# A change to a kernel

A Trainium2 kernel in raw Bass. Each change is traced through the code before it is run; then its result is given, and at the end why.

## The inputs

From the reference program:

~~~python
D_MODEL = 1024
BATCH = 1
SEQ = 256
DEPTH = 1
N_MIXERS = 2
EPS = 1e-5
CONV_WIDTH = 31
CONF_INNER = D_MODEL
SSM_EXPAND = 2
D_INNER = SSM_EXPAND * D_MODEL
SSM_HEAD_DIM = 64
SSM_HEADS = D_INNER // SSM_HEAD_DIM
SSM_GROUPS = 8
SSM_STATE = 128
SSM_CONV = 4
SSD_CHUNK = 128
SSM_CONV_DIM = D_INNER + 2 * SSM_GROUPS * SSM_STATE
SSM_IN_WIDTH = 2 * D_INNER + 2 * SSM_GROUPS * SSM_STATE + SSM_HEADS
N_EXPERTS = 32
TOP_K = 4
D_FF = D_MODEL
SWIGLU_LIMIT = 7.0
SWIGLU_ALPHA = 1.702
MOE_BLOCK = 256
kernel_name = 'hybrid_conformer_mamba2_moe_adaln'
~~~

The reference program's inputs, by name, type and shape:

~~~text
x: float32 [1, 256, 1024]
c: float32 [1, 1024]
ada_w: float32 [1, 1024, 6144]
ada_b: float32 [1, 6144]
mix_norm_g: float32 [1, 1024]
ffn_norm_g: float32 [1, 1024]
conf_pw1_w: float32 [1, 1024, 2048]
conf_pw1_b: float32 [1, 2048]
conf_dw_w: float32 [1, 31, 1024]
conf_dw_b: float32 [1, 1024]
conf_ln_g: float32 [1, 1024]
conf_ln_b: float32 [1, 1024]
conf_pw2_w: float32 [1, 1024, 1024]
conf_pw2_b: float32 [1, 1024]
ssm_in_w: float32 [0, 1024, 6176]
ssm_conv_w: float32 [0, 4, 4096]
ssm_conv_b: float32 [0, 4096]
ssm_dt_bias: float32 [0, 32]
ssm_a_log: float32 [0, 32]
ssm_d: float32 [0, 32]
ssm_norm_g: float32 [0, 2048]
ssm_out_w: float32 [0, 2048, 1024]
router_w: float32 [1, 1024, 32]
router_b: float32 [1, 32]
exp_w1: float32 [1, 32, 1024, 2048]
exp_b1: float32 [1, 32, 2048]
exp_w2: float32 [1, 32, 1024, 1024]
exp_b2: float32 [1, 32, 1024]
final_norm_g: float32 [1024]
~~~

## The kernel

This version passes the check below. Parts that the changes do not touch are left out, as marked.

~~~python
from contextlib import ExitStack
import concourse.bass as bass
from concourse import mybir
F32 = mybir.dt.float32
BF16 = mybir.dt.bfloat16
I32 = mybir.dt.int32
U32 = mybir.dt.uint32
ALU = mybir.AluOpType
ACT = mybir.ActivationFunctionType
AX = mybir.AxisListType
P = 128
EPS = 1e-5
LIMIT = 7.0
ALPHA = 1.702
TOP_K = 4
NARROW = 64
# ... lines 17 to 25 stand in the diff
    E = router_w.shape[2]
    F = exp_w2.shape[2]
    TAPS = dw_w.shape[1]
    PAD = TAPS - 1
    KT = D // P
    TT = T // P
    H = F // 2
    EXTRA = 8
    NCH = 12
    GROUPS = 3
    stream = [("ada", k) for k in range(KT)]
    for t in range(KT):
        stream += [("pw1", t)]
    stream += [("ada", KT + k) for k in range(2 * KT)]
    stream += [("pw2", q) for q in range(4)]
    number = {what: n for n, what in enumerate(stream)}
    CH_EXP = len(stream)
    assert E == 32 and T == 2 * WIDE and D == 1024 and NCH == RING and CH_EXP % RING == 0
    ctx = ExitStack()
    with ctx:
        def sb(name, shape, dt=F32):
# ... lines 47 to 71 stand in the diff
            xT[:, 4 + 2 * n:6 + 2 * n, :].rearrange("p k s -> p (k s)") for n in range(2)]
        glu = sb("glu", [P, 2, T])
        gate4 = glu[:, 0, :].rearrange("p (t r e) -> p t r e", t=TT, r=4)
        gateT4 = glu[:, 1, :]
        onehot = sb("onehot", [P, 2, TT, P])
        onehotT = sb("onehotT", [P, 2, TT, P])
# ... lines 78 to 91 stand in the diff
        cwide = sb("cwide", [P, KT, 32])
        modcol = sb("modcol", [P, GROUPS, 16])
        a1 = sb("a1", [P, KT])
        a2 = sb("a2", [P, KT])
        g1b = sb("g1b", [P, KT])
        b1s = sb("b1s", [3 * E, 2 * F], BF16)
        b1f = sb("b1f", [E, 2 * F])[:, :]
        b2f = sb("b2f", [P, H])
        g2half = sb("g2half", [P, H])
        g2full = sb("g2full", [P, D])
        rw = sb("rw", [P, KT, E])
        rb = sb("rb", [E, 1])
        ident = sb("ident", [P, P])
        mean_of = sb("mean_of", [P, P])
        ones_bf = sb("ones_bf", [P, P], BF16)
        before = sb("before", [P, P], BF16)
# ... lines 108 to 111 left out
        eps = sb("eps", [P, 1])
# ... lines 113 to 136 left out
        fin = sb("fin", [P, TT])
# ... lines 138 to 142 left out
        bank = [ctx.enter_context(nc.psum_tensor(f"bank{n}", [P, 512], F32)) for n in range(8)]
        S_PS = [bank[6:8], bank[4:6]]
        s_x, s_vec, s_dw, s_b1 = sem("x_in"), sem("vec_in"), sem("dw_in"), sem("b1_in")
        s_rw, s_g2b, s_fng, s_out = sem("rw_in"), sem("late_in"), sem("fng_in"), sem("out_done")
        landed = [sem(f"landed{n}") for n in range(RING)]
        used = sem("chunks_used")
        s_const, s_const_v = sem("const_ready"), sem("const_v_ready")
        p_vec, p_dw, p_x, v_vec, v_dw = sem("vec_turned"), sem("dw_turned"), sem("x_turned"), sem("vcol_ready"), sem("dwcol_ready")
        v_xa, v_xv, s_sq, p_st, s_root, s_rstd = (sem(n) for n in
# ... lines 152 to 160 stand in the diff
        p_h2, s_hi, s_rest, s_mid, s_lo = sem("h2_turned"), sem("h_hi"), sem("h_rest"), sem("h_mid"), sem("h_lo")
        s_negm, s_prob, s_mask, p_pos, s_tab = sem("negmax_ready"), sem("prob_ready"), sem("mask_ready"), sem("pos_done"), sem("tables_ready")
        s_h2v, s_lov, s_gate, p_gT, s_gT, p_g2, s_b2g, p_b2, p_x2, s_x2c = (sem(n) for n in
            ("h2_ready_dve", "h_lo_dve", "gate_ready", "gate_turned", "gateT_ready", "g2_spread", "b2g_ready", "b2_done", "x2_turned", "x2_copied"))
        dve = sem("vector_steps")
        pool_s = sem("gpsimd_steps")
        sel_ready, xg_done, xg_ready, oT_done, oT_ready = (sem(n) for n in
            ("select_ready", "gathered", "xg_ready", "onehot_turned", "onehotT_ready"))
        g_clamped, sig_ready, act_ready, aT_done, aT_ready = (sem(n) for n in
            ("g_clamped", "sigmoid_ready", "act_ready", "act_turned", "actT_ready"))
        y_ready, sc_done, acc_done, u_clamped, mid_act = (sem(n) for n in
            ("y_ready", "scattered", "accumulated", "u_clamped", "glu_product"))
        x_sp, x_sel = sem("extra_experts"), sem("extra_selected")
        s_sum, s_ssq, s_fr, s_fin, s_ff = sem("sum_ready"), sem("sumsq_ready"), sem("final_root"), sem("final_scaled"), sem("final_rstd")
        block = ctx.enter_context(nc.Block())
        C0, MG, FG, PB1, DB, LG, LB, PB2, AB = 0, 8, 16, 24, 40, 48, 56, 64, 72
        def w_slot(n):
            return ring[:, n % RING, :]
        def chunk_in(n):
            return landed[n % RING], 16 * (n // RING + 1)
# ... lines 181 to 183 left out
        def either(eng, is_wide, emit):
            with eng.If(is_wide > 0):
                emit(True)
            with eng.Else():
# ... lines 188 to 209 stand in the diff
                if n >= RING:
                    sp.wait_ge(used, n - RING + 1)
                dst = w_slot(n)
                if what == "ada":
                    src = ada_w[0, (k % KT) * P:(k % KT + 1) * P, k // KT * 2048:(k // KT + 1) * 2048]
                elif what == "pw1":
                    dst = dst.rearrange("p (h k n) -> p h k n", h=2, k=KT)
                    src = pw1_v[:, :, :, k * P:(k + 1) * P]
                else:
                    dst = dst.rearrange("p (k n) -> p k n", k=KT)
# ... lines 220 to 225 stand in the diff
                                     exp_b2[0, :, g // 2 * H:(g // 2 + 1) * H]).then_inc(s_g2b, 16)
            w1_rows = exp_w1[0].rearrange("e (k p) n -> e k p n", p=P)
            w2_rows = exp_w2[0].rearrange("e (q a p) n -> e q p a n", p=P, a=2)
            def expert(i, e):
                for q in range(NCH):
                    sp.wait_ge(used, i * NCH + (CH_EXP + q - RING + 1))
                    if q < KT:
                        dst = w_slot(q)
                        src = w1_rows[bass.ds(e, 1), q, :, :].rearrange("e p n -> (e p) n")
                    else:
                        dst = w_slot(q).rearrange("p (a n) -> p a n", a=2)
                        src = w2_rows[bass.ds(e, 1), q - KT, :, :, :].rearrange("e p a n -> (e p) a n")
                    sp.dma_start(dst, src).then_inc(landed[q], 16)
            with sp.Fori(0, E) as e:
                expert(e, e)
            sp.wait_ge(s_tab, 1)
            more = sp.value_load(extras[0:1, 0:1], min_val=0, max_val=EXTRA)
            with sp.If(more > 0):
                sp.wait_ge(x_sp, 1)
                with sp.Fori(0, more) as i:
                    e = sp.value_load(eidx[0:1, bass.ds(i, 1)], min_val=0, max_val=E - 1)
                    expert(i + E, e)
            for t in range(TT):
                sp.wait_ge(s_fin, t + 1)
                sp.dma_start(out[0, t * P:(t + 1) * P, :], acc[:, t, :]).then_inc(s_out, 16)
            sp.wait_ge(s_out, 16 * TT)
        @block.gpsimd
        def _(pool):
            n = [0]
# ... lines 255 to 261 stand in the diff
            pool.wait_ge(pool_s, 3)
            pool.affine_select(out=ident[:, :], in_=ident[:, :], compare_op=ALU.not_equal, fill=1.0,
                               base=0, pattern=[[-1, P]], channel_multiplier=1).then_inc(s_const, 1)
# ... lines 265 to 269 left out
            pool.iota(iota_w[:, :, :], pattern=[[WIDE, 2], [1, WIDE]], base=0, channel_multiplier=0,
                      allow_small_or_imprecise_dtypes=True).then_inc(s_const, 1)
            pool.iota(iota_n[:, :, :], pattern=[[0, 2], [1, NARROW]], base=0, channel_multiplier=0,
# ... lines 273 to 288 stand in the diff
                pool.tensor_tensor(hsplit[:, 2, t, d0:d0 + 512], rest[b], hsplit[:, 1, t, d0:d0 + 512],
                                   ALU.subtract).then_inc(s_lo, 1)
        @block.scalar
        def _(a):
            n = [0]
            def step(ins):
# ... lines 295 to 300 stand in the diff
            a.activation(cact[:, :], vcol[:, C0:C0 + KT], ACT.Silu).then_inc(s_cact, 1)
            for b in range(2):
                a.wait_ge(p_x, b + 1)
                a.activation(xT[:, 2 * b:2 * b + 2, :], bank[2 + b][:, :].rearrange("p (k s) -> p k s", k=2),
                             ACT.Copy).then_inc(v_xa, 1)
            def squares(lo, hi, src):
                return a.activation(scratch[:, lo:hi, :], src[:, lo:hi, :], ACT.Square)
            a.wait_ge(v_xa, 2)
            squares(0, 4, xT).then_inc(s_sq, 1)
            a.wait_ge(v_xv, 2)
            squares(4, 8, xT).then_inc(s_sq, 1)
            def sqrt(k, b):
                a.wait_ge(p_st, k)
                a.wait_ge(s_const_v, 1)
                a.activation(root, bank[b][:, 0:T], ACT.Sqrt, bias=eps[:, 0:1]).then_inc(s_root, 1)
            sqrt(1, 6)
            def modrow_out(g):
# ... lines 318 to 367 stand in the diff
                             bias=vcol[:, LB + k:LB + k + 1]).then_inc(s_silu, 1)
            modrow_out(2)
            for m in range(KT):
                a.wait_ge(p_pw2, m // 2 + 1) if m % 2 == 0 else a.wait_ge(used, number["pw2", m // 2] + 1)
# ... lines 372 to 375 left out
                a.activation(glu[:, m % 2, :], bank[1 + m % 4][:, 0:T], ACT.Identity,
                             scale=modcol[:, 1, m:m + 1], bias=g1b[:, m:m + 1]).then_inc(s_y2, 1)
                if m >= 1:
                    a.wait_ge(s_x2, m)
# ... lines 380 to 386 stand in the diff
                             bias=modcol[:, 1, 8 + k:9 + k]).then_inc(s_h2, 1)
            for b in range(4):
                t, d0 = b // 2, (b % 2) * 512
                a.wait_ge(p_x2, b + 1)
                a.activation(acc[:, t, d0:d0 + 512], bank[1 + b][:, :], ACT.Copy).then_inc(s_x2c, 1)
            a.dma_start(fng, final_g.partition_broadcast(P)).then_inc(s_fng, 16)
            def high(b):
                t, d0 = b // 2, (b % 2) * 512
                a.wait_ge(p_h2, b + 1)
                a.activation(hsplit[:, 0, t, d0:d0 + 512], bank[1 + b][:, :], ACT.Copy).then_inc(s_hi, 1)
# ... lines 397 to 400 left out
            for b in range(4):
                t, d0 = b // 2, (b % 2) * 512
                a.wait_ge(s_rest, b + 1)
                a.activation(hsplit[:, 1, t, d0:d0 + 512], rest[b], ACT.Copy).then_inc(s_mid, 1)
            a.wait_ge(s_negm, 1)
            for t in range(TT):
                a.activation(prob[:, t, :], top[:, t, 0:TOP_K], ACT.Exp, bias=negm[:, t:t + 1],
                             accum_out=psum4[:, t:t + 1]).then_inc(s_prob, 1)
            def xg_out(cnt, b, w):
                a.wait_ge(xg_done, cnt)
                if w:
                    a.activation(xg[:, b, 0:4, :], bank[4][:, :].rearrange("p (k s) -> p k s", k=4), ACT.Copy)
                    a.activation(xg[:, b, 4:8, :], bank[5][:, :].rearrange("p (k s) -> p k s", k=4),
                                 ACT.Copy).then_inc(xg_ready, 1)
                else:
                    a.activation(xg[:, b, :, 0:NARROW], bank[4][:, :].rearrange("p (k s) -> p k s", k=KT),
                                 ACT.Copy).then_inc(xg_ready, 1)
            def oT_out(cnt, b):
                a.wait_ge(oT_done, cnt)
                a.activation(onehotT[:, b, :, :], bank[6][:, 0:TT * P].rearrange("p (t s) -> p t s", t=TT),
                             ACT.Copy).then_inc(oT_ready, 1)
            def sigmoids(i2, w):
                c = H if w else H // 2
                for h in range(2):
                    a.wait_ge(g_clamped, i2 + (h + 1))
                    a.activation(act[:, h * c:(h + 1) * c], g_lim[h][:, 0:c], ACT.Sigmoid,
                                 scale=ALPHA).then_inc(sig_ready, 1)
            def actT_out(i2, w):
                q = 4 if w else 2
                for h in range(2):
                    a.wait_ge(aT_done, i2 + (h + 1))
                    a.activation(actT[:, q * h:q * h + q, :],
                                 bank[5 - h][:, 0:q * P].rearrange("p (q s) -> p q s", q=q),
                                 ACT.Copy).then_inc(aT_ready, 1)
# ... lines 435 to 456 left out
            for t in range(TT):
                a.wait_ge(s_sum, 1)
                a.activation(ring[:, t, 0:D], acc[:, t, :], ACT.Square, accum_out=ssq[:, t:t + 1]).then_inc(s_ssq, 1)
            for t in range(TT):
                a.wait_ge(s_ssq, t + 1)
                a.activation(fin[:, t:t + 1], ssq[:, t:t + 1], ACT.Sqrt, scale=1.0 / D,
                             bias=eps[:, 0:1]).then_inc(s_fr, 1)
        @block.vector
        def _(v):
            n = [0]
            def step(ins):
                n[0] += 1
                ins.then_inc(dve, 1)
                return n[0]
            def link(ins):
                v.wait_ge(dve, step(ins))
            step(v.memset(ones_bf[:, :], 1.0))
            step(v.memset(mean_of[:, :], 1.0 / D))
# ... lines 475 to 481 stand in the diff
            v.wait_ge(dve, n[0])
            v.wait_ge(s_const_v, 1)
# ... lines 484 to 491 stand in the diff
                              bank[4 + b][:, :].rearrange("p (k s) -> p k s", k=2)).then_inc(v_xv, 1)
            v.wait_ge(s_cact, 1)
            v.tensor_copy(cwide[:, :, :], cact[:, :].unsqueeze(2).to_broadcast([P, KT, 32])).then_inc(s_cwide, 1)
            def rstd_out(k):
                v.wait_ge(s_root, k)
                v.reciprocal(rstd, root).then_inc(s_rstd, 1)
                v.wait_ge(s_rstd, k)
            def over_tiles(ap, k):
                return ap.unsqueeze(1).to_broadcast([P, k, T])
            rstd_out(1)
# ... lines 502 to 518 stand in the diff
                v.tensor_tensor(modcol[:, g, :].rearrange("p (j q) -> p j q", j=4), turned,
                                vcol[:, AB + 16 * g:AB + 16 * g + 16].rearrange("p (j q) -> p j q", j=4),
                                ALU.add).then_inc(s_mod, 1)
                v.wait_ge(s_mod, g + 1)
            v.wait_ge(v_vec, 1)
            modulation(0)
            link(v.scalar_tensor_tensor(out=a1[:, :], in0=modcol[:, 0, 8:16], scalar=1.0, in1=vcol[:, MG:MG + KT],
                                        op0=ALU.add, op1=ALU.mult))
# ... lines 527 to 579 stand in the diff
            v.wait_ge(p_g2, 1)
            v.wait_ge(s_g2b, 16 * 5)
            for r in range(2):
                step(v.tensor_tensor(g2full[:, r * H:(r + 1) * H], bank[6 + r][:, :],
                                     g2full[:, r * H:(r + 1) * H], ALU.add))
# ... lines 585 to 590 stand in the diff
            v.wait_ge(s_x2, KT)
            rstd_out(3)
            for q in range(5):
                if q < 4:
                    v.tensor_tensor(hT[:, 2 * q:2 * q + 2, :], xT[:, 2 * q:2 * q + 2, :],
                                    over_tiles(rstd, 2), ALU.mult).then_inc(s_n2, 1)
                if q:
                    k = 2 * q - 1
                    v.wait_ge(s_n2, q)
                    v.tensor_scalar(hT[:, k, :], hT[:, k, :], a2[:, k:k + 1], modcol[:, 1, 8 + k:9 + k],
                                    ALU.mult, ALU.add).then_inc(s_h2v, 1)
            v.wait_ge(s_n2, 4)
            step(v.memset(onehotT[:, 1, :, :], 0.0))
            v.wait_ge(dve, n[0])
            v.tensor_tensor(b2g, b2f[:, :], g2half[:, :], ALU.mult).then_inc(s_b2g, 1)
            v.wait_ge(p_log, 1)
            v.wait_ge(s_rw, 32)
            v.tensor_scalar(logT[:, :], bank[6][0:E, 0:T], rb[:, 0:1], None, ALU.add).then_inc(s_logT, 1)
            v.wait_ge(p_log2, 1)
            link(v.tensor_copy(logit[:, :, :], bank[7][:, 0:TT * E].rearrange("p (t e) -> p t e", t=TT)))
# ... lines 611 to 613 left out
            v.tensor_scalar(negm[:, :], top[:, :, 0], -1.0, None, ALU.mult).then_inc(s_negm, 1)
# ... lines 615 to 629 left out
            def low(b):
                t, d0 = b // 2, (b % 2) * 512
                v.wait_ge(s_mid, b + 1)
                v.tensor_tensor(hsplit[:, 2, t, d0:d0 + 512], rest[b], hsplit[:, 1, t, d0:d0 + 512],
                                ALU.subtract).then_inc(s_lov, 1)
# ... lines 635 to 694 left out
            def activations(i2, w):
# ... lines 696 to 705 left out
                for h in range(2):
                    v.wait_ge(mid_act, i2 + (h + 1))
                    v.wait_ge(sig_ready, i2 + (h + 1))
                    v.tensor_tensor(act[:, h * c:(h + 1) * c], act[:, h * c:(h + 1) * c], u_lim[h][:, 0:c],
                                    ALU.mult).then_inc(act_ready, 1)
            def y_out(w):
                if w:
                    v.tensor_tensor(ysb[:, 0, :], bank[2][:, :], g2full[:, 0:H], ALU.mult)
                    v.tensor_tensor(ysb[:, 1, :], bank[3][:, :], g2full[:, H:], ALU.mult).then_inc(y_ready, 1)
                else:
                    v.tensor_tensor(ysb[:, 0, :], bank[2][:, :], g2half[:, :], ALU.mult).then_inc(y_ready, 1)
            def item(it, j, ws):
                i, i2 = it * UNROLL, it * (2 * UNROLL) + 2 * j
                ch = it * (UNROLL * NCH) + (CH_EXP + NCH * j)
                def select_next(w):
                    v.wait_ge(used, ch - 4)
# ... lines 722 to 725 left out
                def middle(w):
                    v.wait_ge(used, ch + KT)
                    activations(i2, w)
                    v.wait_ge(used, ch + NCH)
# ... lines 730 to 734 left out
            v.tensor_scalar(eidx[:, :], order[0:1, :], -1.0, float(E), ALU.mult, ALU.add).then_inc(x_sp, 1)
# ... lines 736 to 749 left out
            with v.If(more > 0):
                with v.Fori(0, more) as i:
# ... lines 752 to 754 left out
                    v.wait_ge(used, i * NCH + (CH_EXP + E * NCH + KT))
                    activations(i * 2 + 2 * E, True)
                    v.wait_ge(used, i * NCH + (CH_EXP + E * NCH + NCH))
# ... lines 758 to 761 left out
                    v.tensor_copy(most[:, :], eps[:, :]).then_inc(x_sel, 1)
# ... lines 763 to 765 left out
            v.tensor_copy(frstd[:, 0:1], eps[:, :]).then_inc(s_sum, 1)
            v.wait_ge(s_fng, 16)
            for t in range(TT):
                v.wait_ge(s_fr, t + 1)
                v.reciprocal(frstd[:, t:t + 1], fin[:, t:t + 1]).then_inc(s_ff, 1)
                v.wait_ge(s_ff, t + 1)
                v.scalar_tensor_tensor(out=acc[:, t, :], in0=acc[:, t, :], scalar=frstd[:, t:t + 1], in1=fng,
                                       op0=ALU.mult, op1=ALU.mult).then_inc(s_fin, 1)
        @block.tensor
        def _(pe):
            mm, tr = pe.matmul, pe.transpose
# ... lines 777 to 786 stand in the diff
                    ins = tr(bank[2 + k // 2][:, (k % 2) * T + t * P:(k % 2) * T + (t + 1) * P],
                             acc[:, t, k * P:(k + 1) * P], ident[:, :])
                if k % 2:
                    ins.then_inc(p_x, 1)
            def mean(b, src, k):
                return mm(bank[b][:, 0:T], mean_of[:, :], src[:, k, :], start=(k == 0), stop=(k == KT - 1))
            pe.wait_ge(s_const_v, 1)
            for k in range(KT):
                if k % 4 == 0:
                    pe.wait_ge(s_sq, k // 4 + 1)
                ins = mean(6, scratch, k)
            ins.then_inc(p_st, 1)
            def ada(kk):
# ... lines 800 to 809 stand in the diff
                pe.wait_ge(s_row, g + 1)
                if g:
                    pe.wait_ge(s_mod, g)
# ... lines 813 to 838 stand in the diff
                    for k in range(KT):
                        if t == 0 and h == 0:
                            pe.wait_ge(s_h, k + 1)
                        ins = mm(bank[1 + t % 2][:, h * T:(h + 1) * T], w[:, h, k, :], hT[:, k, :],
                                 start=(k == 0), stop=(k == KT - 1))
# ... lines 844 to 890 stand in the diff
                t, d0 = b // 2, (b % 2) * 4
                for k in range(4):
                    ins = tr(bank[1 + b][:, k * P:(k + 1) * P], xT[:, d0 + k, t * P:(t + 1) * P], ident[:, :])
                ins.then_inc(p_x2, 1)
            pe.wait_ge(s_rw, 32)
            for k in range(KT):
                pe.wait_ge(s_h2v if k % 2 else s_h2, k // 2 + 1)
                ins = mm(bank[6][0:E, 0:T], rw[:, k, :], hT[:, k, :], start=(k == 0), stop=(k == KT - 1))
            ins.then_inc(p_log, 1)
            pe.wait_ge(s_logT, 1)
            for t in range(TT):
                ins = tr(bank[7][:, t * E:(t + 1) * E], logT[:, t * P:(t + 1) * P], ident[0:E, 0:E])
            ins.then_inc(p_log2, 1)
            for b in range(4):
                t, d0 = b // 2, (b % 2) * 4
                pe.wait_ge(s_x2c, b + 1)
                for k in range(4):
                    ins = tr(bank[1 + b][:, k * P:(k + 1) * P], hT[:, d0 + k, t * P:(t + 1) * P], ident[:, :])
# ... lines 909 to 915 left out
            mm(pos[:, 2 * E:3 * E], ones_bf[:, :], mask_bf[:, 1, :], start=False, stop=True).then_inc(p_pos, 1)
# ... lines 917 to 942 left out
            def up_bias(b, w):
                for n in range(2):
                    for h in range(2):
                        m, dst = (WIDE, bank[2 * h + n][:, :]) if w else (NARROW, bank[n][64 * h:64 * h + 64, :])
                        mm(dst, bias_of[:, b, 0:m], b1s[:, n * F + h * H:n * F + (h + 1) * H],
                           start=True, stop=False)
            def up(i, b, w, ks):
                for k in ks:
                    wk = arrived(i, k)
                    for n in range(2):
                        for h in range(2):
                            m, dst = (WIDE, bank[2 * h + n][:, :]) if w else (NARROW, bank[n][64 * h:64 * h + 64, :])
# ... lines 955 to 957 left out
            def down(i, i2, w):
# ... lines 959 to 966 left out
                for f in range(KT):
# ... lines 968 to 970 left out
                    for r in range(2):
                        if w:
                            dst, lhsT = bank[2 + r][:, :], actT[:, f, :]
                        else:
                            dst, lhsT = bank[2][64 * r:64 * r + 64, :], actT[:, f % 4, 64 * (f // 4):64 * (f // 4) + 64]
# ... lines 976 to 1065 left out
~~~

## The check

Each version is built for the chip and then run in the instruction-level simulator with its race detector on. The run must end, and the outputs must be finite and agree with the reference within bounds. A version can fail by a data race, a semaphore race, a deadlock, NaN or inf, wrong values, a read of memory that it has not written, or a refusal by the build. The simulator fills memory that was never written with NaN and refuses most reads of bytes that still belong to an earlier tile.

## Change 1, to the kernel above

~~~diff
--- before.py
+++ after.py
@@ -17,9 +17,8 @@
 WIDE = 128
 RING = 12
 UNROLL = 2
-PE_TAPS, PE_TAPS_LAST = 3, 9
-POOL_TAPS, POOL_TAPS_LAST = 12, 10
-DIAGS = PE_TAPS + PE_TAPS_LAST
+SHIFTS = 4
+BLK = 32
 def build_trunk(nc, x, c, ada_w, ada_b, mix_g, ffn_g, pw1_w, pw1_b, dw_w, dw_b, ln_g, ln_b,
                 pw2_w, pw2_b, router_w, router_b, exp_w1, exp_b1, exp_w2, exp_b2, final_g, out):
     T, D = x.shape[1], x.shape[2]
@@ -47,25 +46,20 @@
             return ctx.enter_context(nc.sbuf_tensor(name, shape, dt))
         def sem(name):
             return ctx.enter_context(nc.semaphore(name))
-        def share(t):
-            on_pe = PE_TAPS_LAST if t == KT - 1 else PE_TAPS
-            return on_pe, on_pe + (POOL_TAPS_LAST if t == KT - 1 else POOL_TAPS)
-        diags_to = [sum(share(u)[0] for u in range(t + 1)) for t in range(KT)]
-        def pairs(t):
-            return (share(t)[1] - share(t)[0]) // 2
-        pairs_to = [sum(pairs(u) for u in range(t + 1)) for t in range(KT)]
         ring = sb("ring", [P, RING, 2048])
         xT = sb("xT", [P, KT, T])
         hT = sb("hT", [P, KT, T])
         acc = sb("acc", [P, TT, D])
-        arena = sb("arena", [P, KT * (PAD + T) + KT * T])
-        upad = arena[:, 0:KT * (PAD + T)].rearrange("p (k s) -> p k s", k=KT)
-        conv = arena[:, KT * (PAD + T):].rearrange("p (k s) -> p k s", k=KT)
+        STEPS = (TAPS + SHIFTS - 1) // SHIFTS
+        NB = P // BLK
+        UW = T + STEPS * SHIFTS
+        arena = sb("arena", [P, 2 * NB * UW + KT * T])
+        ushift = arena[:, 0:2 * NB * UW].rearrange("p (b g s) -> p b g s", b=2, g=NB)
+        conv = arena[:, 2 * NB * UW:].rearrange("p (k s) -> p k s", k=KT)
         hsplit = arena[:, 0:3 * TT * D // 2].bitcast(BF16).rearrange("p (a t d) -> p a t d", a=3, t=TT)
         scratch = sb("scratch", [P, KT, T])
         flat = scratch[:, :, :].rearrange("p k s -> p (k s)")
-        diag = flat[:, 0:DIAGS * P].rearrange("p (n c) -> p n c", n=DIAGS)
-        convb = flat[:, DIAGS * P:DIAGS * P + T]
+        taps_w = flat.rearrange("p (b q g c) -> p b q g c", b=2, q=STEPS, g=NB)
         g_lim, u_lim = ([flat[:, (2 * n + h) * H:(2 * n + h + 1) * H] for h in range(2)] for n in range(2))
         b2g = flat[:, 0:H]
         rest = [flat[:, H:2 * H], flat[:, 3 * H:4 * H]] + [
@@ -78,14 +72,17 @@
         vrow = onehot[:, 0, 0, :]
         root, rstd = (onehotT[:, n, :, :].rearrange("p t c -> p (t c)") for n in range(2))
         vcol = sb("vcol", [P, 120])
-        dwcol = sb("dwcol", [P, KT * TAPS])
+        wcol = sb("wcol", [P, 2, STEPS, 16])
+        eye = sb("eye", [P, BLK])
         xg = sb("xg", [P, 2, KT, WIDE])
-        dwrow = xg[:, :, :, :].rearrange("p a k s -> p (a k s)")[0:TAPS, 0:D]
+        xgflat = xg[:, :, :, :].rearrange("p a k s -> p (a k s)")
+        dwrow = xgflat[:, 0:2 * P].rearrange("p (h j c) -> p h j c", h=2, j=SHIFTS)
         act = sb("act", [P, F])
         actT = sb("actT", [P, 8, P])
-        poolsum, products = (xg[:, 1 - n, :, :].rearrange("p (b n a) s -> p b n (a s)", b=2, n=2) for n in range(2))
-        def pair(n):
-            return products[:, n % 2, :, :]
+        ubuf = act[:, 0:2 * T].rearrange("p (b s) -> p b s", b=2)
+        csq = act[:, 2 * T:4 * T].rearrange("p (b s) -> p b s", b=2)
+        lnvar = actT[:, 4:6, :].rearrange("p q c -> p (q c)")
+        stat = onehot[:, :, :, :].rearrange("p b t c -> p (b t c)")
         modrow = actT[:, 0:4, :].rearrange("p q c -> p (q c)")
         ysb = sb("ysb", [P, 2, H])
         cact = sb("cact", [P, KT])
@@ -152,9 +149,11 @@
             ("xT_by_act", "xT_by_dve", "squares_ready", "stat_ready", "root_ready", "rstd_ready"))
         s_cact, s_cwide, s_b1f, s_acc_free = sem("cact_ready"), sem("cwide_ready"), sem("b1_split"), sem("acc_free")
         s_row, p_row, s_mod, s_h = sem("modrow_ready"), sem("modrow_turned"), sem("mod_ready"), sem("h_ready")
-        s_glu, s_u, s_diag, p_taps, g_taps, s_prod, g_added = (sem(n) for n in
-            ("glu_ready", "u_ready", "diag_ready", "pe_taps_done", "pool_taps_done", "product_ready", "product_added"))
-        s_conv, s_cent, s_silu = sem("conv_ready"), sem("centred"), sem("silu_ready")
+        s_glu, s_u, s_sv, s_sa, s_tapw, p_taps, s_pad = (sem(n) for n in
+            ("glu_ready", "u_ready", "u_shifted_by_dve", "u_shifted_by_act", "tap_weights_ready", "pe_taps_done", "pads_zeroed"))
+        s_conv, s_csq, s_stat, s_m2, s_var = (sem(n) for n in
+            ("conv_ready", "conv_squared", "sums_ready", "mean_squared", "variance_ready"))
+        s_cent, s_silu, s_eye = sem("centred"), sem("silu_ready"), sem("eye_ready")
         s_nrm = sem("ln_normed")
         p_pw2, s_y2, s_x2, s_n2, s_h2 = sem("pw2_done"), sem("y_scaled"), sem("x2_ready"), sem("x2_normed"), sem("h2_ready")
         p_log, s_logT, p_log2, s_logit = sem("logitsT_done"), sem("logT_ready"), sem("logits_done"), sem("logit_ready")
@@ -188,22 +187,7 @@
                 emit(False)
         @block.sync
         def _(sp):
-            def row(v, at, k):
-                sp.dma_start(vrow[at:at + k, :], v.rearrange("(r b) -> r b", b=P)).then_inc(s_vec, 16)
             sp.dma_start(acc[:, :, :], x[0].rearrange("(t p) d -> p t d", p=P)).then_inc(s_x, 16)
-            row(c[0], C0, 8)
-            row(mix_g[0], MG, 8)
-            row(ffn_g[0], FG, 8)
-            row(pw1_b[0], PB1, 16)
-            row(dw_b[0], DB, 8)
-            row(ln_g[0], LG, 8)
-            row(ln_b[0], LB, 8)
-            row(pw2_b[0], PB2, 8)
-            row(ada_b[0], AB, 48)
-            sp.dma_start(dwrow, dw_w[0]).then_inc(s_dw, 16)
-            sp.dma_start(rw[:, :, :], router_w[0].rearrange("(k p) e -> p k e", p=P)).then_inc(s_rw, 16)
-            sp.dma_start(b1f, exp_b1[0]).then_inc(s_b1, 16)
-            sp.dma_start(rb[:, :], router_b[0].rearrange("(e a) -> e a", a=1)).then_inc(s_rw, 16)
             pw1_v = pw1_w[0].rearrange("(k p) (h n) -> p h k n", p=P, h=2)
             pw2_v = pw2_w[0].rearrange("(k p) n -> p k n", p=P)
             for n, (what, k) in enumerate(stream):
@@ -220,6 +204,9 @@
                     src = pw2_v[:, :, k * 256:(k + 1) * 256]
                 sp.dma_start(dst, src).then_inc(landed[n % RING], 16)
                 if n == RING - 1:
+                    sp.dma_start(rw[:, :, :], router_w[0].rearrange("(k p) e -> p k e", p=P)).then_inc(s_rw, 16)
+                    sp.dma_start(rb[:, :], router_b[0].rearrange("(e a) -> e a", a=1)).then_inc(s_rw, 16)
+                    sp.dma_start(b1f, exp_b1[0]).then_inc(s_b1, 16)
                     sp.dma_start(g2full[:, :], ada_b[0, 5 * D:6 * D].partition_broadcast(P)).then_inc(s_g2b, 16)
                     for g in range(4):
                         sp.dma_start(b2f[g * E:(g + 1) * E, :],
@@ -255,7 +242,7 @@
             def step(ins):
                 n[0] += 1
                 ins.then_inc(pool_s, 1)
-            added = [0]
+            pool.memset(dwrow, 0.0).then_inc(s_pad, 1)
             step(pool.memset(ident[:, :], 0.0))
             step(pool.memset(pick[:, :, :], 0.0))
             step(pool.memset(before[:, :], 1.0))
@@ -273,16 +260,7 @@
                       allow_small_or_imprecise_dtypes=True).then_inc(s_const, 1)
             pool.iota(iota_e[:, :], pattern=[[1, E]], base=0, channel_multiplier=0,
                       allow_small_or_imprecise_dtypes=True).then_inc(s_const, 1)
-            for t in range(KT):
-                sums = poolsum[:, t % 2, :, :]
-                for m in range(1, pairs(t)):
-                    pool.wait_ge(s_prod, 2 * (pairs_to[t] - (pairs(t) - 1 - m)))
-                    if m > 1:
-                        pool.wait_ge(g_added, added[0])
-                    pool.tensor_tensor(sums, sums, pair(added[0]), ALU.add).then_inc(g_added, 1)
-                    added[0] += 1
-                pool.wait_ge(g_added, added[0])
-                pool.tensor_tensor(sums[:, 0, :], sums[:, 0, :], sums[:, 1, :], ALU.add).then_inc(g_taps, 1)
+            pool.memset(ushift, 0.0).then_inc(s_pad, 1)
             for b in (0, 2):
                 t, d0 = b // 2, (b % 2) * 512
                 pool.wait_ge(s_mid, b + 1)
@@ -295,6 +273,24 @@
                 n[0] += 1
                 ins.then_inc(act_s, 1)
                 return n[0]
+            def row(v, at, k):
+                a.dma_start(vrow[at:at + k, :], v.rearrange("(r b) -> r b", b=P)).then_inc(s_vec, 16)
+            row(c[0], C0, 8)
+            row(mix_g[0], MG, 8)
+            row(ffn_g[0], FG, 8)
+            row(pw1_b[0], PB1, 16)
+            row(dw_b[0], DB, 8)
+            row(ln_g[0], LG, 8)
+            row(ln_b[0], LB, 8)
+            row(pw2_b[0], PB2, 8)
+            row(ada_b[0], AB, 48)
+            a.wait_ge(s_pad, 1)
+            for q in range(STEPS):
+                there = min(SHIFTS, TAPS - SHIFTS * q)
+                for h in range(2):
+                    a.dma_start(dwrow[16 * q:16 * q + 16, h, 0:there, :],
+                                dw_w[0, SHIFTS * q:SHIFTS * q + there, h * 512:(h + 1) * 512].rearrange(
+                                    "j (g c) -> g j c", c=BLK)).then_inc(s_dw, 16)
             a.wait_ge(p_vec, 1)
             a.activation(vcol[:, :], bank[0][:, 0:120], ACT.Copy).then_inc(v_vec, 1)
             a.wait_ge(v_vec, 1)
@@ -318,50 +314,41 @@
                 a.wait_ge(used, number["ada", g * KT + KT - 1] + 1)
                 if g:
                     a.wait_ge(p_row, g)
-                a.activation(modrow, bank[7][:, :], ACT.Copy).then_inc(s_row, 1)
+                a.activation(modrow, bank[7 - g % 2][:, :], ACT.Copy).then_inc(s_row, 1)
             modrow_out(0)
-            def diagonals(t):
+            def shifts_act(t):
+                a.wait_ge(s_u, t + 1)
                 if t >= 2:
                     a.wait_ge(p_taps, t - 1)
-                for m in range(share(t)[0]):
-                    s = (t % 2) * PE_TAPS + m
-                    a.activation(diag[:, s, :], ident[:, :], ACT.Copy,
-                                 scale=dwcol[:, t * TAPS + m:t * TAPS + m + 1]).then_inc(s_diag, 1)
-            made = [0]
-            def tap_products(t):
-                a.wait_ge(s_u, t + 1)
+                for j, g in ((2, 2), (2, 3), (3, 0), (3, 1), (3, 2), (3, 3)):
+                    ins = a.activation(ushift[BLK * j:BLK * j + BLK, t % 2, g, PAD - j:PAD - j + T],
+                                       ubuf[BLK * g:BLK * g + BLK, t % 2, :], ACT.Copy)
+                ins.then_inc(s_sa, 1)
+            def conv_out(t):
+                a.wait_ge(p_taps, t + 1)
+                a.activation(conv[:, t, :], bank[3 + t % 2][:, 0:T], ACT.Identity,
+                             bias=vcol[:, DB + t:DB + t + 1]).then_inc(s_conv, 1)
                 if t >= 2:
-                    a.wait_ge(s_conv, t - 1)
-                lo, hi = share(t)
-                for m in range(lo, hi, 2):
-                    if m == lo:
-                        dst = poolsum[:, t % 2, :, :]
-                    else:
-                        if made[0] >= 2:
-                            a.wait_ge(g_added, made[0] - 1)
-                        dst = pair(made[0])
-                        made[0] += 1
-                    for n in range(2):
-                        a.activation(dst[:, n, :], upad[:, t, m + n:m + n + T], ACT.Copy,
-                                     scale=dwcol[:, t * TAPS + m + n:t * TAPS + m + n + 1]).then_inc(s_prod, 1)
-            a.wait_ge(v_dw, 1)
-            a.wait_ge(s_b1f, 5)
-            diagonals(0)
+                    a.wait_ge(s_stat, t - 1)
+                a.activation(csq[:, t % 2, :], bank[3 + t % 2][:, 0:T], ACT.Square,
+                             bias=vcol[:, DB + t:DB + t + 1]).then_inc(s_csq, 1)
+            a.wait_ge(s_pad, 2)
             for t in range(KT):
                 a.wait_ge(used, number["pw1", t] + 1)
                 if t >= 2:
                     a.wait_ge(s_u, t - 1)
                 a.activation(glu[:, t % 2, :], bank[1 + t % 2][:, T:2 * T], ACT.Sigmoid,
                              bias=vcol[:, PB1 + 8 + t:PB1 + 9 + t]).then_inc(s_glu, 1)
-                tap_products(t)
-                if t + 1 < KT:
-                    diagonals(t + 1)
+                shifts_act(t)
+                if t:
+                    conv_out(t - 1)
+            a.activation(fin[:, 0:1], eps[:, :], ACT.Sqrt)
+            conv_out(KT - 1)
+            a.wait_ge(p_st, 2)
+            a.activation(lnvar, bank[5][:, 0:T], ACT.Square).then_inc(s_m2, 1)
+            a.wait_ge(s_var, 1)
+            a.activation(root, lnvar, ACT.Sqrt, bias=eps[:, 0:1]).then_inc(s_root, 1)
             modrow_out(1)
-            a.wait_ge(p_taps, KT)
-            for q in range(4):
-                a.wait_ge(s_cent, q + 1)
-                squares(2 * q, 2 * q + 2, conv).then_inc(s_sq, 1)
-            sqrt(3, 6)
             for k in range(KT):
                 a.wait_ge(s_nrm, k // 2 + 1)
                 a.activation(conv[:, k, :], conv[:, k, :], ACT.Silu, scale=vcol[:, LG + k:LG + k + 1],
@@ -380,7 +367,7 @@
                     squares(m - 1, m, xT).then_inc(s_sq, 1)
             a.wait_ge(s_x2, KT)
             squares(KT - 1, KT, xT).then_inc(s_sq, 1)
-            sqrt(4, 5)
+            sqrt(3, 5)
             for k in range(0, KT, 2):
                 a.wait_ge(s_n2, k // 2 + 1)
                 a.activation(hT[:, k, :], hT[:, k, :], ACT.Identity, scale=a2[:, k:k + 1],
@@ -475,7 +462,6 @@
             step(v.memset(slot[:, :, :], -1.0))
             step(v.memset(gate[:, :, :], 0.0))
             step(v.memset(bsel[:, :], 0.0))
-            step(v.memset(upad[:, :, 0:PAD], 0.0))
             v.memset(ysb[:, :, :], 0.0).then_inc(y_ready, 1)
             step(v.memset(wide[:, :], 0))
             v.memset(eps[:, :], EPS).then_inc(s_const_v, 1)
@@ -484,8 +470,8 @@
             v.wait_ge(s_const, 7)
             for b in range(3):
                 step(v.tensor_copy(bsel[E * b:E * b + E, 0:E], ident[0:E, 0:E]))
-            v.wait_ge(p_dw, 1)
-            v.tensor_copy(dwcol[:, :], bank[1][:, 0:KT * TAPS]).then_inc(v_dw, 1)
+            v.tensor_reduce(eye[:, :], ident[:, :].rearrange("p (j c) -> p c j", j=SHIFTS), AX.X, ALU.add
+                            ).then_inc(s_eye, 1)
             for b in range(2):
                 v.wait_ge(p_x, b + 3)
                 v.tensor_copy(xT[:, 4 + 2 * b:6 + 2 * b, :],
@@ -502,17 +488,6 @@
             v.wait_ge(v_xa, 2)
             v.wait_ge(v_xv, 2)
             link(v.tensor_tensor(hT[:, :, :], xT[:, :, :], over_tiles(rstd, KT), ALU.mult))
-            r1 = flat[0:E, :]
-            v.wait_ge(s_b1, 16)
-            v.tensor_copy(b1s[0:E, :], b1f).then_inc(s_b1f, 1)
-            v.wait_ge(s_b1f, 1)
-            v.tensor_tensor(r1, b1f, b1s[0:E, :], ALU.subtract).then_inc(s_b1f, 1)
-            v.wait_ge(s_b1f, 2)
-            v.tensor_copy(b1s[E:2 * E, :], r1).then_inc(s_b1f, 1)
-            mid = b1f.bitcast(BF16)[:, 0:2 * F]
-            v.tensor_copy(mid, r1).then_inc(s_b1f, 1)
-            v.wait_ge(s_b1f, 4)
-            v.tensor_tensor(b1s[2 * E:3 * E, :], r1, mid, ALU.subtract).then_inc(s_b1f, 1)
             def modulation(g):
                 v.wait_ge(p_row, g + 1)
                 turned = bank[0][:, :].rearrange("p (q j r) -> p j q r", q=4, j=4)[:, :, :, 0]
@@ -527,53 +502,71 @@
             for k in range(KT):
                 v.tensor_scalar(hT[:, k, :], hT[:, k, :], a1[:, k:k + 1], modcol[:, 0, k:k + 1],
                                 ALU.mult, ALU.add).then_inc(s_h, 1)
+            v.wait_ge(p_dw, 1)
+            v.tensor_copy(wcol[:, :, :, :], bank[1][:, 0:2 * P].rearrange("p (h q g) -> p h q g", h=2, q=STEPS)
+                          ).then_inc(v_dw, 1)
+            v.wait_ge(v_dw, 1)
+            v.wait_ge(s_eye, 1)
+            def tap_weights(t):
+                if t >= 2:
+                    v.wait_ge(p_taps, t - 1)
+                at = NB * (t % 4)
+                v.tensor_tensor(taps_w[:, t % 2, :, :, :],
+                                wcol[:, t // 4, :, at:at + NB].unsqueeze(3).to_broadcast([P, STEPS, NB, BLK]),
+                                eye[:, :].unsqueeze(1).unsqueeze(1).to_broadcast([P, STEPS, NB, BLK]),
+                                ALU.mult).then_inc(s_tapw, 1)
             def gated(t):
                 v.wait_ge(s_glu, t + 1)
-                v.scalar_tensor_tensor(out=upad[:, t, PAD:], in0=bank[1 + t % 2][:, 0:T],
+                if t >= 2:
+                    v.wait_ge(s_sa, t - 1)
+                v.scalar_tensor_tensor(out=ubuf[:, t % 2, :], in0=bank[1 + t % 2][:, 0:T],
                                        scalar=vcol[:, PB1 + t:PB1 + t + 1], in1=glu[:, t % 2, :],
                                        op0=ALU.add, op1=ALU.mult).then_inc(s_u, 1)
-            def taps(t):
-                sums = [conv[:, t, :], convb]
-                last = [0, 0]
+            def shifts_dve(t):
                 v.wait_ge(s_u, t + 1)
-                v.wait_ge(dve, n[0])
-                for m in range(share(t)[1], TAPS):
-                    s = m % 2
-                    w = dwcol[:, t * TAPS + m:t * TAPS + m + 1]
-                    src = upad[:, t, m:m + T]
-                    if not last[s]:
-                        last[s] = step(v.tensor_scalar(sums[s], src, w, vcol[:, DB + t:DB + t + 1] if s else 0.0,
-                                                       ALU.mult, ALU.add))
-                    else:
-                        v.wait_ge(dve, last[s])
-                        last[s] = step(v.scalar_tensor_tensor(out=sums[s], in0=src, scalar=w, in1=sums[s],
-                                                              op0=ALU.mult, op1=ALU.add))
-                    if t and m == share(t)[1] + 5:
-                        others_taps(t - 1)
-                v.wait_ge(dve, n[0])
-                link(v.tensor_tensor(sums[0], sums[0], sums[1], ALU.add))
-            def others_taps(t):
-                v.wait_ge(p_taps, t + 1)
-                link(v.tensor_tensor(conv[:, t, :], conv[:, t, :], bank[3 + t % 2][:, 0:T], ALU.add))
-                v.wait_ge(g_taps, t + 1)
-                v.tensor_tensor(conv[:, t, :], conv[:, t, :], poolsum[:, t % 2, 0, :], ALU.add).then_inc(s_conv, 1)
+                if t >= 2:
+                    v.wait_ge(p_taps, t - 1)
+                for j, g in [(j, g) for j in range(2) for g in range(NB)] + [(2, 0), (2, 1)]:
+                    ins = v.tensor_copy(ushift[BLK * j:BLK * j + BLK, t % 2, g, PAD - j:PAD - j + T],
+                                        ubuf[BLK * g:BLK * g + BLK, t % 2, :])
+                ins.then_inc(s_sv, 1)
+            def sums(t):
+                v.wait_ge(s_conv, t + 1)
+                v.wait_ge(s_csq, t + 1)
+                if t == 0:
+                    v.tensor_copy(stat[:, 0:T], conv[:, 0, :])
+                    v.tensor_copy(stat[:, T:2 * T], csq[:, 0, :]).then_inc(s_stat, 1)
+                else:
+                    v.wait_ge(s_stat, t)
+                    v.tensor_tensor(stat[:, 0:T], stat[:, 0:T], conv[:, t, :], ALU.add)
+                    v.tensor_tensor(stat[:, T:2 * T], stat[:, T:2 * T], csq[:, t % 2, :], ALU.add).then_inc(s_stat, 1)
+            v.wait_ge(s_pad, 2)
+            tap_weights(0)
             for t in range(KT):
                 gated(t)
-                taps(t)
-            others_taps(KT - 1)
-            v.wait_ge(p_st, 2)
-            v.wait_ge(s_conv, KT)
-            for q in range(4):
+                shifts_dve(t)
+                if t + 1 < KT:
+                    tap_weights(t + 1)
+                if t:
+                    sums(t - 1)
+            sums(KT - 1)
+            def centre(q):
                 v.tensor_tensor(conv[:, 2 * q:2 * q + 2, :], conv[:, 2 * q:2 * q + 2, :],
                                 over_tiles(bank[5][:, 0:T], 2), ALU.subtract).then_inc(s_cent, 1)
-            modulation(1)
-            link(v.tensor_tensor(g1b[:, :], modcol[:, 1, 0:8], vcol[:, PB2:PB2 + KT], ALU.mult))
-            v.wait_ge(s_root, 2)
+            v.wait_ge(p_st, 2)
+            v.wait_ge(s_m2, 1)
+            v.tensor_tensor(lnvar, bank[5][:, T:2 * T], lnvar, ALU.subtract).then_inc(s_var, 1)
+            centre(0)
+            centre(1)
+            rstd_out(2)
+            centre(2)
+            centre(3)
             v.wait_ge(s_cent, 4)
-            rstd_out(2)
             for q in range(4):
                 v.tensor_tensor(conv[:, 2 * q:2 * q + 2, :], conv[:, 2 * q:2 * q + 2, :],
                                 over_tiles(rstd, 2), ALU.mult).then_inc(s_nrm, 1)
+            modulation(1)
+            link(v.tensor_tensor(g1b[:, :], modcol[:, 1, 0:8], vcol[:, PB2:PB2 + KT], ALU.mult))
             modulation(2)
             link(v.scalar_tensor_tensor(out=a2[:, :], in0=modcol[:, 2, 0:8], scalar=1.0, in1=vcol[:, FG:FG + KT],
                                         op0=ALU.add, op1=ALU.mult))
@@ -585,6 +578,17 @@
             v.wait_ge(dve, n[0])
             for r in range(2):
                 step(v.tensor_copy(g2half[64 * r:64 * r + 64, :], g2full[64 * r:64 * r + 64, r * H:(r + 1) * H]))
+            r1 = xgflat[0:E, :]
+            v.wait_ge(s_b1, 16)
+            v.tensor_copy(b1s[0:E, :], b1f).then_inc(s_b1f, 1)
+            v.wait_ge(s_b1f, 1)
+            v.tensor_tensor(r1, b1f, b1s[0:E, :], ALU.subtract).then_inc(s_b1f, 1)
+            v.wait_ge(s_b1f, 2)
+            v.tensor_copy(b1s[E:2 * E, :], r1).then_inc(s_b1f, 1)
+            mid = b1f.bitcast(BF16)[:, 0:2 * F]
+            v.tensor_copy(mid, r1).then_inc(s_b1f, 1)
+            v.wait_ge(s_b1f, 4)
+            v.tensor_tensor(b1s[2 * E:3 * E, :], r1, mid, ALU.subtract).then_inc(s_b1f, 1)
             for m in range(KT):
                 v.wait_ge(s_y2, m + 1)
                 v.tensor_tensor(xT[:, m, :], xT[:, m, :], glu[:, m % 2, :], ALU.add).then_inc(s_x2, 1)
@@ -777,10 +781,6 @@
             pe.wait_ge(s_const, 7)
             pe.wait_ge(s_vec, 16 * 9)
             tr(bank[0][:, 0:120], vrow[0:120, :], ident[0:120, 0:120]).then_inc(p_vec, 1)
-            pe.wait_ge(s_dw, 16)
-            for k in range(KT):
-                ins = tr(bank[1][:, k * TAPS:(k + 1) * TAPS], dwrow[:, k * P:(k + 1) * P], ident[0:TAPS, 0:TAPS])
-            ins.then_inc(p_dw, 1)
             pe.wait_ge(s_x, 16)
             for k in range(KT):
                 for t in range(TT):
@@ -800,10 +800,10 @@
                 g, k = kk // KT, kk % KT
                 n = number["ada", kk]
                 pe.wait_ge(*chunk_in(n))
-                if k == 0 and g:
-                    pe.wait_ge(s_row, g)
+                if k == 0 and g == 2:
+                    pe.wait_ge(s_row, 1)
                 for j in range(4):
-                    ins = mm(bank[7][32 * j:32 * j + 32, :], cwide[:, k, :], w_slot(n)[:, 512 * j:512 * j + 512],
+                    ins = mm(bank[7 - g % 2][32 * j:32 * j + 32, :], cwide[:, k, :], w_slot(n)[:, 512 * j:512 * j + 512],
                              start=(k == 0), stop=(k == KT - 1))
                 ins.then_inc(used, 1)
             def turn_row(g):
@@ -813,26 +813,33 @@
                 for q in range(4):
                     ins = tr(bank[0][:, q * P:(q + 1) * P], modrow[:, q * P:(q + 1) * P], ident[:, :])
                 ins.then_inc(p_row, 1)
+            pe.wait_ge(s_dw, 16 * 2 * STEPS)
+            for h in range(2):
+                ins = tr(bank[1][:, h * P:(h + 1) * P], dwrow[:, h, :, :].rearrange("p j c -> p (j c)"), ident[:, :])
+            ins.then_inc(p_dw, 1)
             pe.wait_ge(s_cwide, 1)
             pe.wait_ge(v_vec, 1)
-            pe.wait_ge(v_dw, 1)
             for k in range(KT):
                 ada(k)
             turn_row(0)
             def taps(t):
-                pe.wait_ge(s_u, t + 1)
-                pe.wait_ge(s_diag, diags_to[t])
+                pe.wait_ge(s_tapw, t + 1)
+                pe.wait_ge(s_sv, t + 1)
+                pe.wait_ge(s_sa, t + 1)
                 if t >= 2:
-                    pe.wait_ge(s_conv, t - 1)
-                last = share(t)[0] - 1
-                for m in range(last + 1):
-                    ins = mm(bank[3 + t % 2][:, 0:T], diag[:, (t % 2) * PE_TAPS + m, :], upad[:, t, m:m + T],
-                             start=(m == 0), stop=(m == last))
+                    pe.wait_ge(s_csq, t - 1)
+                for q in range(STEPS):
+                    for g in range(NB):
+                        ins = mm(bank[3 + t % 2][BLK * g:BLK * g + BLK, 0:T], taps_w[:, t % 2, q, g, :],
+                                 ushift[:, t % 2, g, SHIFTS * q:SHIFTS * q + T],
+                                 start=(q == 0), stop=(q == STEPS - 1))
                 ins.then_inc(p_taps, 1)
             for t in range(KT):
                 n = number["pw1", t]
                 pe.wait_ge(*chunk_in(n))
                 w = w_slot(n).rearrange("p (h k n) -> p h k n", h=2, k=KT)
+                if t == 0:
+                    pe.wait_ge(v_dw, 1)
                 if t >= 2:
                     pe.wait_ge(s_u, t - 1)
                 for h in range(2):
@@ -844,47 +851,47 @@
                 ins.then_inc(used, 1)
                 if t:
                     taps(t - 1)
-            for k in range(8):
+            ada(KT)
+            ada(KT + 1)
+            taps(KT - 1)
+            ada(KT + 2)
+            ada(KT + 3)
+            pe.wait_ge(s_stat, KT)
+            mm(bank[5][:, :], mean_of[:, :], stat, start=True, stop=True).then_inc(p_st, 1)
+            for k in range(4, KT):
                 ada(KT + k)
-            taps(KT - 1)
-            for k in range(8, KT):
-                ada(KT + k)
-            for k in range(KT):
-                pe.wait_ge(s_conv, k + 1)
-                ins = mean(5, conv, k)
-            ins.then_inc(p_st, 1)
-            turn_row(1)
             for k in range(4):
                 ada(2 * KT + k)
-            pe.wait_ge(s_root, 1)
-            for k in range(KT):
-                pe.wait_ge(s_sq, 2 + k // 2 + 1)
-                ins = mean(6, scratch, k)
-            ins.then_inc(p_st, 1)
+            turn_row(1)
             for k in range(4, KT):
                 ada(2 * KT + k)
-            for m in range(KT):
+            def pw2(m, k):
+                w = w_slot(number["pw2", m // 2]).rearrange("p (k n) -> p k n", k=KT)
+                return mm(bank[1 + m % 4][:, 0:T], w[:, k, (m % 2) * P:(m % 2 + 1) * P], conv[:, k, :],
+                          start=(k == 0), stop=(k == KT - 1))
+            pe.wait_ge(*chunk_in(number["pw2", 0]))
+            for k in range(KT):
+                pe.wait_ge(s_silu, k + 1)
+                first_y = pw2(0, k)
+                second_y = pw2(1, k)
+            first_y.then_inc(p_pw2, 1)
+            second_y.then_inc(used, 1)
+            for m in range(2, KT):
                 if m == 2:
                     turn_row(2)
                     pe.wait_ge(s_root, 2)
                     for r in range(2):
                         ins = mm(bank[6 + r][:, :], pick[:, r, :], modrow, start=True, stop=True)
                     ins.then_inc(p_g2, 1)
-                n = number["pw2", m // 2]
                 if m % 2 == 0:
-                    pe.wait_ge(*chunk_in(n))
-                w = w_slot(n).rearrange("p (k n) -> p k n", k=KT)
+                    pe.wait_ge(*chunk_in(number["pw2", m // 2]))
                 if m >= 4:
                     pe.wait_ge(s_y2, m - 3)
                 for k in range(KT):
-                    if m == 0:
-                        pe.wait_ge(s_silu, k + 1)
-                    ins = mm(bank[1 + m % 4][:, 0:T], w[:, k, (m % 2) * P:(m % 2 + 1) * P], conv[:, k, :],
-                             start=(k == 0), stop=(k == KT - 1))
+                    ins = pw2(m, k)
                 ins.then_inc(used if m % 2 else p_pw2, 1)
-            pe.wait_ge(s_cent, 4)
             for k in range(KT):
-                pe.wait_ge(s_sq, 6 + k + 1)
+                pe.wait_ge(s_sq, 2 + k + 1)
                 ins = mean(5, scratch, k)
             ins.then_inc(p_st, 1)
             for b in range(4):
~~~

### Trace

1. Hunks in order.
 - Constants: the tap split goes; SHIFTS=4, BLK=32.
 - Buffers: `ushift`, `conv` in `arena`; `taps_w` over `scratch`; `wcol`, `eye` replace `dwcol`; `dwrow` in `xg`; `ubuf`, `csq` in `act`; `lnvar` in `actT`; `stat` over `onehot`.
 - Semaphores: s_sv, s_sa, s_tapw, s_pad, s_csq, s_stat, s_m2, s_var, s_eye arrive; s_diag, g_taps, s_prod, g_added go.
 - SP: row and tap loads move to ACT; rw, rb, b1f load after chunk 11.
 - Pool: two memsets with s_pad replace the tap sums.
 - ACT: shifts, `conv_out`, `lnvar`; `modrow_out` on bank 7-g%2; sqrt(3,5).
 - DVE: `eye`, `wcol`, `tap_weights`, shifts, sums, variance; `modulation(1)` after the norm; the b1 split later, with `r1` in `xg`.
 - PE: taps as 32-column tiles, one statistics matmul on bank 5, reordered ada, paired pw2, s_sq base 2.

2. Sizes. TAPS=31 gives STEPS=8, NB=4, UW=288. `taps_w` takes 2·8·4·32=2048, exactly `flat`. `dwrow` takes 2·4·32=256 columns on 128=8·16 partitions. `stat` has 512 columns, and `ubuf` with `csq` fills 1024=F. SBUF grows by 64+1024+128-992=224 bytes per partition; the total is not formable, and the growth is small.

3. Does the convolution index correctly? Partition 32j+c of `ushift` at column s holds u[s-30+j]. Step q reads `SHIFTS * q:SHIFTS * q + T`, hence u[s+4q+j-30], which is tap m=4q+j. First: m=0 reads u[s-30]. Last: q=7, j=3 is m=31, whose weight is zero because `there`=3 leaves the memset zeros. Columns end at 284, within 288, and column 283 of j=3 was zeroed. Values are right.

4. Are the weights placed to match? Row 16q+g, half h, (j,c) loads channel 512h+32g+c. After the transpose, `wcol[32j+c,h,q,g]` holds it. Tile t uses h=t//4 and at=4(t%4); t=5 gives channels 512+128+32g+c=640+32g+c. `eye` sums four identity blocks: 1 where p%32==c. The tap_weights operands have three free dims, and both inputs start at partition 0, so the two-quadrant hang that the Trainium skill describes on the VectorE page cannot arise. The argument order of `v.tensor_reduce(..., AX.X, ALU.add` is something the Trainium skill does not say; a small residual.

5. `dwrow` chain: the first Pool memset increments s_pad; ACT waits for 1, issues 8·2=16 DMAs, 256 in total; PE waits for `16 * 2 * STEPS`=256, the full sum, so no partial count matters. s_vec reaches 9·16=144, likewise awaited whole. ACT issues both sets before waiting for p_vec, so no cycle.

6. Bank 1: PE transposes the weights into it, DVE copies it out and raises v_dw, and PE at t==0 waits for v_dw before pw1. DVE needs p_row 1 first, which PE issues before that wait. Closed.

7. Loop by hand.
 - t=0: sigmoid, `gated(0)`, s_u=1; both shift sets run; `tap_weights(0)`, then `(1)`.
 - t=1: PE runs pw1(1), then taps(0), needing s_tapw, s_sv and s_sa at 1, all from trip 0. ACT `conv_out(0)` follows p_taps 1; DVE `sums(0)` follows it.
 - t=4: `gated(4)` overwrites ubuf slot 0 after s_sa 3, so ACT's shifts(2) are done; DVE's own are covered by its wait for p_taps 3 in `tap_weights(4)`, since PE's taps(2) waited for s_sv 3. Shifts wait for p_taps 3, so taps(2) has left ushift slot 0. `tap_weights(5)` waits for p_taps 4, releasing tile 3's weights. `conv_out(3)` waits for s_stat 2, so sums(1) has left csq slot 1. PE taps(3) waits for s_csq 2, so ACT has left bank 4 after tile 1.
 - Last: taps(7) follows ada(9); `conv_out(7)`, `sums(7)`, s_stat=8, then the bank 5 matmul. No wait points forward.

8. Do the four groups per tap bank damage each other's bits? They sit in quadrants 0 to 3 of one bank. The PSUM page of the Trainium skill says that first_mm clears only the quadrants written and that groups in different quadrants are independent. `start=(q == 0)` is therefore right for each g, and different column tiles may use one bank.

9. Are the pads and the first values written? Pool zeroes all of `ushift`; both writers wait for s_pad 2. DVE writes ten (j,g) blocks and ACT the other six: sixteen, disjoint. The taps wait for both, and the pad columns are never overwritten.

10. ada banks: g=1 uses bank 6, last read by `sqrt(1, 6)`, which precedes s_row 1 awaited in `turn_row(0)`. g=2 uses bank 7 after s_row 1. `modrow` is rewritten only after p_row g. The `used` order stays in stream order, and second_y keeps the pw2 increment.

11. Statistics: `mm(bank[5][:, :], mean_of[:, :], stat` gives mean and mean square. ACT squares the mean, s_m2; only then does DVE touch bank 5, so the two reads do not collide. s_var gates the root, which is s_root 2; `rstd_out(2)` and s_cent 4 gate the product. Later counts: p_st 3, s_root 3 and s_sq 2+k+1 agree. The removed PE wait on s_cent is covered: s_sq 3 follows s_x2, which follows all centring on DVE.

12. Aliases. `taps_w` over `scratch`: first written after s_root 1, hence after PE's first mean; ACT's next squares follow p_taps 8 in `conv_out(7)`. `r1` over `dwrow`: DVE waited for p_dw. `stat` over `vrow`: DVE waited for v_vec. `hsplit` over `ushift` and `conv`: PE is long past both, and ACT's write needs p_h2. ACT's dropped s_b1f 5 guarded `r1` in `flat`, which it no longer occupies. `b1s` reaches PE through later DVE increments.

13. Moved read: does ACT's `scale=modcol[:, 1, m:m + 1], bias=g1b` still follow its writer? Formerly s_nrm came after `modulation(1)` and g1b; now both come after s_nrm, so s_silu and p_pw2 no longer cover m=0. Lines 372 to 375, just before this read, are left out. The printed lines neither show nor exclude a wait there, so this remains the open point and not a proven fault.

14. Deadlock at the tail: ACT's root needs s_var; `modrow_out(1)` needs ada(15), which PE issues after s_stat 8; `turn_row(1)` needs s_row 2; `modulation(1)` needs p_row 2. `modrow_out(2)` needs p_row 2 and ada(23), both before pw2, and `turn_row(2)` needs s_mod 2. The DVE wait for p_g2 comes after these. It drains.

15. Weighing: values, slots, banks and counts agree throughout. The riskiest new access is the reuse of `ushift` and `taps_w`, closed by `v.wait_ge(p_taps, t - 1)` and its ACT twin. The g1b ordering is the likeliest failure, as a data race. The forecast is a pass.

Verdict before the run: it passes the check (chance of passing: 77 in 100).

### Result

The version passed the check. It also gave the right result on a Trainium2 chip.

## Why change 1 passed

A near version failed with a data race:

~~~text
PsumBankConflict: PSUM bank conflict (core 0): Activation READ(bank5) and the earlier DVE READ(bank5) both use PSUM bank 5, partitions 0-31, and nothing orders them: the earlier instruction is DVE instruction #141 and engine Activation is only synchronized with DVE instructions through #140.
Prior Instruction I-1134 : DVE TensorTensor wait:S[stat_ready]>=2 out=[dt.float32@arena_set+2304:[[4352, 128], [1, 512]]] in=[dt.float32@arena_set+2304:[[4352, 128], [1, 512]], dt.float32@bank5_set:[[512, 128], [0, 2], [1, 256]]] op=AluOpType.subtract  update:S[centred]++1
[cut]
~~~

From that version to this one:

~~~diff
--- before.py
+++ after.py
@@ -555,7 +555,7 @@
                                 over_tiles(bank[5][:, 0:T], 2), ALU.subtract).then_inc(s_cent, 1)
             v.wait_ge(p_st, 2)
-            centre(0)
             v.wait_ge(s_m2, 1)
             v.tensor_tensor(lnvar, bank[5][:, T:2 * T], lnvar, ALU.subtract).then_inc(s_var, 1)
+            centre(0)
             centre(1)
             rstd_out(2)
~~~

The tightest place is bank 5 after the single statistics matmul. ACT reads it in `a.activation(lnvar, bank[5][:, 0:T], ACT.Square).then_inc(s_m2, 1)`; DVE reads it for the variance and again in `centre`. ACT waits only for `p_st` 2, so DVE must stay out until ACT has finished. What does that is `v.wait_ge(s_m2, 1)`, standing before every DVE read of this matmul's result in bank 5: the variance subtract and then `centre(0)` to `centre(3)`.

The near version put `centre(0)` between `v.wait_ge(p_st, 2)` and `v.wait_ge(s_m2, 1)`. Both engines were then released by the same matmul. The message names I-1134, the DVE subtract that updates `centred` and reads `bank5_set`, against an Activation READ of bank 5: likely the Square, whose instruction is cut. ACT knew DVE only through #140, and the conflict is with #141.

The rule is in the message and on the PSUM page: two engines may not access one bank and quadrant together, and two reads count. The columns need not meet. The later ACT use of `lnvar` reads SBUF, so nothing on ACT competes with `centre`.

The trace in hindsight. The forecast was right. Step 11 decides it: it names ACT's square, `s_m2`, and that only then DVE touches bank 5, which is what the near version broke. Step 15 ranks the reuse of `ushift` and `taps_w` as riskiest instead; the near run points to bank 5.

Steps 13 and 15 left the ordering of `g1b` and `modcol` before ACT's scaled copy open because of left-out lines. The pass settles that the checker found no race there; the unseen line itself remains unread. Step 4's doubt about the `tensor_reduce` arguments is settled too: the build accepted them and the values agreed.

To carry over. When a change lets ScalarE and VectorE both read one PSUM bank after the same matmul, check that one engine's first read waits for the other's last; two reads conflict as well.
